# A change to a kernel

A Trainium2 kernel in raw Bass for eight cores. Each change is traced through the code before it is run; then its result is given, and at the end why.

## The inputs

From the reference program:

~~~python
D_MODEL = 2048
BATCH = 1
SEQ = 256
DEPTH = 1
DEC_BATCH = 8
DEC_SEQ = 4
PAST_LEN = 2048
PAGE_SIZE = 128
MIX_WIDTH = D_MODEL
N_HEADS = 8
QK_NOPE = 128
QK_ROPE = 64
QK_HEAD = QK_NOPE + QK_ROPE
V_HEAD = 128
ATTN_WIDTH = N_HEADS * V_HEAD
Q_LORA = 512
KV_LORA = 256
POOL_WIDTH = MIX_WIDTH - ATTN_WIDTH
POOL_WINDOWS = (2, 4, 8, 16)
N_POOL_GROUPS = len(POOL_WINDOWS)
POOL_GROUP = POOL_WIDTH // N_POOL_GROUPS
POOL_HIST = max(POOL_WINDOWS) - 1
IN_WIDTH = Q_LORA + KV_LORA + QK_ROPE + POOL_WIDTH
SPLITS = (Q_LORA, Q_LORA + KV_LORA, Q_LORA + KV_LORA + QK_ROPE)
D_FF = ((8 * D_MODEL + 3 * 256 - 1) // (3 * 256)) * 256
ROPE_THETA = 10000.0
EPS = 1e-6
Q_BLOCK = 128
SCALE = QK_HEAD ** -0.5
kernel_name = "hymba_mla_multiscale_pool_adaln_step"
~~~

The reference program's inputs, by name, type and shape, before any split over the cores:

~~~text
x_prompt: float32 [1, 256, 2048]
x_sample: float32 [8, 4, 2048]
cache_kv_latent: float32 [1, 160, 128, 256]
cache_k_rope: float32 [1, 160, 128, 64]
state_pool: float32 [1, 8, 15, 1024]
page_table: int32 [8, 16]
c_prompt: float32 [1, 2048]
c_sample: float32 [8, 2048]
w_mod: float32 [1, 2048, 12288]
b_mod: float32 [1, 12288]
norm1: float32 [1, 2048]
w_in: float32 [1, 2048, 1856]
q_a_norm: float32 [1, 512]
w_q_b: float32 [1, 512, 1536]
kv_a_norm: float32 [1, 256]
w_kv_b: float32 [1, 256, 2048]
q_norm_nope: float32 [1, 128]
q_norm_rope: float32 [1, 32]
k_norm_nope: float32 [1, 128]
k_norm_rope: float32 [1, 32]
w_pool: float32 [1, 4, 256, 256]
b_pool: float32 [1, 4, 256]
pool_scale: float32 [1, 1024]
w_out: float32 [1, 2048, 2048]
norm2: float32 [1, 2048]
w_gate: float32 [1, 2048, 5632]
w_up: float32 [1, 2048, 5632]
w_down: float32 [1, 5632, 2048]
~~~

## The kernel

This version passes the check below. Parts that the changes do not touch are left out, as marked.

~~~python
from contextlib import ExitStack
import numpy as np
import concourse.bass as bass
from concourse import mybir
P = 128
F32 = mybir.dt.float32
I32 = mybir.dt.int32
ALU = mybir.AluOpType
ACT = mybir.ActivationFunctionType
AX = mybir.AxisListType.X
NCORES = 8
EPS = 1e-6
ROPE_THETA = 10000.0
POOL_WINDOWS = (2, 4, 8, 16)
NEG = -1e30
SLOTS = 9
SLOT = 2048
TABLES = ("bmodT", "vecT", "gqk", "kv_gain", "cosA", "sinA", "mask", "selg", "fold")
HALF_AT = 64
class Chain:
    def __init__(self, eng, sem):
        self.eng, self.sem, self.n = eng, sem, 0
    def link(self, ins):
        ins.then_inc(self.sem, 1)
        self.n += 1
        self.eng.wait_ge(self.sem, self.n)
def hybrid_step(nc, t, o):
    KD, XC = t["xT"].shape[1:]
    D = KD * P
    T = o["y"].shape[0]
    HIST, PW = t["hist"].shape
    NT = HIST - o["hist"].shape[0]
    NO = T - NT
    TE = T + HIST
    S = XC - NT
    KVL = t["wk"].shape[1] * P
    CW = t["cache"].shape[1]
    RP = CW - KVL
    HALF = RP // 2
    NPG = t["pages"].shape[1]
    PAST = NPG * P
    QL = t["w_in"].shape[1] - PW - CW
    KQ, KL, KU = QL // P, KVL // P, PW // P
    H = t["wk"].shape[2] // P
    QKH = 3 * t["w_q_b"].shape[3] // H
    NOPE = QKH - RP
    FF = t["w_down"].shape[0]
    SCALE = float(QKH) ** -0.5
    NG = 6
    KT = S // P
    NKEY = NPG + KT + 1
    R = H * NT
    HG = P // NO
    EG = H // HG
    BLK = 512
    ZKV, ZU = QL, QL + KVL + RP
    FCH = [(c, min(1024, FF - c)) for c in range(0, FF, 1024)]
    assert KD == 16 and T <= HALF_AT and TE <= HALF_AT and KL == 2 and NOPE == P and QL == BLK and PW == 2 * BLK and D == 4 * BLK
    assert KT == 2 and EG == 2 and R == 32 and NPG == 16 and QKH * H == 3 * BLK
    with ExitStack() as ctx:
        sem = lambda name: ctx.enter_context(nc.semaphore(name))
        base = (nc.sbuf_base + 63) // 64 * 64
        top = [base]
        def region(nbytes):
            at = top[0]
            top[0] += (nbytes + 31) // 32 * 32
            assert top[0] <= nc.sbuf_usable_end, (top[0], nc.sbuf_usable_end)
            return at
        def sb(name, shape, dt=F32, at=None):
            n = int(np.prod(shape[1:])) * 4
            return nc.alloc_sbuf_tensor_at(name, shape, dt, offset=region(n) if at is None else at)
        ring = [sb(f"ring{s}", [P, SLOT]) for s in range(SLOTS)]
        RX = region(KD * XC * 4)
        RC = region(NPG * CW * 4)
        xT = sb("xT", [P, KD, XC], at=RX)
        cachetok = sb("cachetok", [P, NPG, CW], at=RC)
        RL = region(KL * PAST * 4)
        latT = sb("latT", [P, KL, PAST], at=RL)
        aT = sb("aT", [P, FF // P, HALF_AT], at=RL)
        krT = sb("krT", [RP, PAST])
        RW = region(KL * H * P * 4)
        wk = sb("wk", [P, KL, H * P], at=RW)
        ext = sb("ext", [P, PW])
        xtok = sb("xtok", [P, 2, BLK])
        RG = region(2 * 2 * XC * 4)
        xsq = [sb(f"xsq{j}", [P, 2, XC], at=RG + 2 * XC * 4 * j) for j in range(2)]
        g1tok = sb("g1tok", [P, 2, BLK], at=RG)
        RM = region(2 * BLK * 4)
        modrow = [sb(f"modrow{s}", [P, BLK], at=RM + BLK * 4 * s) for s in range(2)]
        xacc = sb("xacc", [P, 2, XC], at=RM)
        RQ = region(H * KVL * 4)
        sqk = sb("sqk", [P, H * P], at=RQ)
        wkT = sb("wkT", [P, H, KVL], at=RQ)
        modT = sb("modT", [P, 4, KD, 2])
        bgate = sb("bgate", [4, 2, BLK])
        cT = sb("cT", [P, KD, 2])
        cs = sb("cs", [P, KD, 32])
        ident = sb("ident", [P, P])
        ones = sb("ones", [P, P])
        NVEC = 2 * KD + KQ + 2 * KU
        widths = dict(zip(TABLES, (NG * KD, NVEC, 4, KVL, KT * HALF, KT * HALF, S, 4 * HALF_AT, P)))
        assert sum(widths.values()) == t["tables"].shape[1]
        tables = sb("tables", [P, t["tables"].shape[1]])
        ends = np.cumsum(list(widths.values())).tolist()
        bmodT, vecT, gqk, kvgain, cosA, sinA, mask, selg, fold = (tables[:, e - w:e] for e, w in zip(ends, widths.values()))
        cosA, sinA = (v.rearrange("p (j n) -> p j n", j=KT) for v in (cosA, sinA))
        selg = selg.rearrange("p (j n) -> p j n", j=4)
        norm1T, norm2T = vecT[:, 0:KD], vecT[:, KD:2 * KD]
        qaT = vecT[:, 2 * KD:2 * KD + KQ]
        bpoolT, pscaleT = vecT[:, 2 * KD + KQ:2 * KD + KQ + KU], vecT[:, 2 * KD + KQ + KU:NVEC]
        cosO, sinO = sb("cosO", [T, 1, HALF]), sb("sinO", [T, 1, HALF])
        newmask = sb("newmask", [R, NT])
        cpool = sb("cpool", [TE + HIST, 4, T])
        onehot = sb("onehot", [4, 4, HALF_AT])
        esel = sb("esel", [H, EG, P])
        pages = sb("pages", [P, NPG], I32)
        lane = sb("lane", [P, NPG], I32)
        idx = sb("idx", [P, NPG], I32)
        rx = sb("rx", [P, XC])
        rk = sb("rk", [P, NKEY, H])
        krs = sb("krs", [P, NKEY])
        rkexp = sb("rkexp", [P, NPG, R])
        rkexpN = sb("rkexpN", [NT, R])
        stz = sb("stz", [P, 4])
# ... lines 125 to 140 left out
        PTN = sb("PTN", [NT, R])
# ... lines 142 to 145 left out
        ss1 = sb("ss1", [P, 1])
        rn2 = sb("rn2", [P, 1])
        dn = sb("dn", [P, P])
        qtok = sb("qtok", [T, H, QKH], at=RX)
        sqq = sb("sqq", [T, H * QKH], at=RX + 6144)
        rope_t = [sb(f"rope_t{j}", [P, H, HALF], at=RX + 12288 + 1024 * j) for j in range(4)]
        sS = sb("sS", [R, PAST + NT], at=RX)
        rkBs = sb("rkBs", [P, BLK], at=RX + 8256)
        PTS = sb("PTS", [P, NPG, R], at=RX + 12352)
        dgP = sb("dgP", [P, EG, P], at=RX + 14400)
        junk = sb("junk", [P, 2, BLK], at=RX)
        assert 12288 + 4096 <= KD * XC * 4 and 14400 + EG * P * 4 <= KD * XC * 4
        sP = sb("sP", [P, EG, S], at=RW)
        rkBp = sb("rkBp", [P, EG, S], at=RW + 2048)
        PTP = sb("PTP", [P, KT, EG * P], at=RW + 4096)
        h2T = sb("h2T", [P, KD, HALF_AT], at=RC)
        sg = sb("sg", [P, BLK], at=RC + 4096)
        act_t = [sb(f"act_t{j}", [P, BLK], at=RC + 6144 + 2048 * j) for j in range(2)]
        assert 6144 + 4096 <= NPG * CW * 4
        g2tok = sb("g2tok", [P, 2, BLK], at=RW)
        pair = [ctx.enter_context(nc.psum_tensor(f"pair{i}", [P, 2, BLK], F32)) for i in range(4)]
        B = [pair[i // 2][:, i % 2, :] for i in range(8)]
        slot_full = [sem(f"slot_full{s}") for s in range(SLOTS)]
        page_full = [sem(f"page_full{j}") for j in range(NPG)]
        names = """c_loaded pages_loaded x_loaded ident_loaded wk_loaded small_loaded tile_used idx_ready ones_ready cs_zero st_ready cs_ready x_sq x_added x_turned
            xtok_ready x_ss rx_ms rx_sd x_normed cache_turned cache_T kn_done kn_sq kn_red modrow_ready mod_turned mod_out a1_ready h_dve h_act kv_ready
            z_ss z_ms z_sd cq_ready dq_ready u_ready lat_ready lat_turned latTn_ready krTn_ready rk_ms rk_sd rkexp_ready rkn_ready pool_diff dT_ready
            mixP_ready qc_turned cqT_ready qtok_ready q_roped q_sq q_ms q_sd q_normed q_turned qnT_ready qr_ready wk_turned wkT_ready qabs_done qabs_act
            qabs_dve rkT_turned rkT_ready sn_done s_done rkB_ready s_scaled mS_ready pS_ready dgS_ready pS_turned PTS_ready PTN_ready olS_done olS_ready
            sp_done rkBp_ready mP_ready pP_ready dgP_ready pP_turned PTP_ready olP_done olP_ready mixA_ready x1_ready x1_ss folded n2_ms n2_sd dn_ready
            x1_turned h2_ready silu_ready act_ready act_turned aT_ready y_ready dve_chain act_chain stored stored_h1 caches_stored""".split()
        s = {n: sem(n) for n in names}
        stream, END = [], {}
        def slot_view(n, *dims):
            v = ring[n % SLOTS][:, 0:int(np.prod(dims))]
            if len(dims) == 2:
                v = v.rearrange("p (a b) -> p a b", a=dims[0])
            return v
        def feed(src, *dims, ends=None):
            if len(src.shape) == 3:
                src = src.rearrange("p a b -> p (a b)")
            stream.append((src, dims))
            if ends:
                END[ends] = len(stream)
        rows = lambda w, k, c0, c1: w[k * P:(k + 1) * P, c0:c1]
        w_mod, w_in, w_out, w_down = t["w_mod"], t["w_in"], t["w_out"], t["w_down"]
        MOD_ORDER = (0, 1, 3, 4, 2, 5)
        WOUT_ORDER = [*range(H, KD), *range(H)]
        AT_X = 2
        MODS = (1, 1, 2, 3) + (2, 3) * 5 + (2, 2)
        Z_MODS = 14
        TURN = [next(j + 1 for j in range(NPG) if sum(MODS[:j + 1]) >= KD * (i + 1)) for i in range(2)]
        assert len(MODS) == NPG and TURN[0] > AT_X and TURN[1] < NPG and 3 * KD <= sum(MODS) + Z_MODS < 4 * KD
        GAPS = dict(start=2, pool=2, qc=2, lat=2, kn16=2, kn17=2, kn18=2, wkturn=2, qturn=2, qabs=4, s=4, sp=4, spb=4, pts=4, ptp=3,
# ... lines 200 to 202 left out
        def feed_mods(n):
            for _ in range(n):
                i, k = divmod(mod_at[0], KD)
                g = MOD_ORDER[i]
                feed(w_mod[g, k], D, ends=f"mod{i}" if k == KD - 1 else None)
                mod_at[0] += 1
        def feed_gaps(*names):
            for name in names:
                feed_mods(GAPS[name])
        feed_mods(sum(MODS))
        for k in range(KD):
            feed(rows(w_in, k, 0, w_in.shape[1]), w_in.shape[1], ends="z")
            feed_mods(k < Z_MODS)
        feed_gaps("start", "pool")
        feed(t["w_pool"], 8, PW // 4, ends="pool")
        feed_gaps("qc", "lat")
        for c in range(3):
            feed(t["w_q_b"][c], KQ, BLK, ends=f"q{c}")
        feed_gaps("kn16", "kn17", "kn18", "wkturn", "qturn")
        feed_gaps("qabs", "s", "sp", "spb", "pts", "ptp", "olat")
        feed(t["wv"], KL, H * P, ends="heads")
        feed_gaps("heads")
        for k in WOUT_ORDER:
            feed(rows(w_out, k, 0, D), D, ends="wout")
        for i, (c0, n) in enumerate(FCH):
            kk = SLOT // n
            for q in range(KD // kk):
                for name in ("w_gate", "w_up"):
                    feed(t[name][c0 * KD // SLOT + q], kk, n, ends=f"ff{i}")
        WHOLE, ALL = FF // P - 2, FF // P
        for k in range(WHOLE):
            feed(rows(w_down, k, 0, D), D)
        for a in range(2):
            for k in range(WHOLE, ALL):
                feed(rows(w_down, k, a * D // 2, (a + 1) * D // 2), D // 2, ends=f"down{a}")
        block = ctx.enter_context(nc.Block())
        def bcast(ap, n):
            return ap.unsqueeze(len(ap.shape)).to_broadcast(list(ap.shape) + [n])
        halves = ((0, slice(0, T)), (1, slice(HALF_AT, HALF_AT + T)))
        heads = range(H)
        y = o["y"].rearrange("n (a h c) -> n a h c", a=2, h=2)
        SMALL = dict(tables=tables, bgate=bgate, cosO=cosO, sinO=sinO, newmask=newmask, cpool=cpool, onehot=onehot, esel=esel)
        N_SMALL = len(SMALL) + 1
        @block.sync
        def _(sp):
            sp.dma_start(pages[:, :], t["pages"]).then_inc(s["pages_loaded"], 16)
            sp.dma_start(lane[:, :], t["lane"]).then_inc(s["pages_loaded"], 16)
            for n, (src, dims) in enumerate(stream):
                if n >= SLOTS:
                    sp.wait_ge(s["tile_used"], n - SLOTS + 1)
                sp.dma_start(ring[n % SLOTS][:, 0:int(np.prod(dims))], src).then_inc(slot_full[n % SLOTS], 16)
            for a in range(2):
                sp.wait_ge(s["y_ready"], a + 1)
                sp.dma_start(y[:, a, 0], xtok[0:T, a, :]).then_inc(s["stored"], 16)
            sp.wait_ge(s["stored"], 16 * 2)
            sp.wait_ge(s["stored_h1"], 16 * 2)
            sp.wait_ge(s["caches_stored"], 16 * 6)
        @block.gpsimd
        def _(pool):
            pool.memset(cs[:, :, :], 0.0).then_inc(s["cs_zero"], 1)
            pool.memset(ones[:, :], 1.0).then_inc(s["ones_ready"], 1)
            pool.memset(rk[:, :, :], 1.0)
            pool.memset(krs[:, :], 1.0)
            pool.memset(stz[:, :], 1.0)
            pool.memset(mixT[:, :, :], 0.0).then_inc(s["st_ready"], 1)
            pool.wait_ge(s["idx_ready"], 1)
            for j in range(NPG):
                pool.indirect_dma_start(out=cachetok[:, j, :], out_offset=None, in_=t["cache"],
                                        in_offset=bass.IndirectOffsetOnAxis(ap=idx[:, j:j + 1], axis=0)).then_inc(page_full[j], 16)
            for n, dst in SMALL.items():
                pool.dma_start(dst[tuple(slice(None) for _ in dst.shape)], t[n]).then_inc(s["small_loaded"], 16)
            pool.dma_start(ext[TE:TE + HIST, :], t["hist"]).then_inc(s["small_loaded"], 16)
            pool.dma_start(o["hist"], t["hist"][NT:HIST, :]).then_inc(s["caches_stored"], 16)
            pool.wait_ge(s["u_ready"], 1)
            pool.dma_start(o["u"], ext[0:T, :]).then_inc(s["caches_stored"], 16)
            pool.wait_ge(s["lat_ready"], 1)
            pool.dma_start(o["lat_p"], lattok[0:NO, 0, 0:KVL]).then_inc(s["caches_stored"], 16)
            pool.dma_start(o["kr_p"], lattok[0:NO, 0, KVL:CW]).then_inc(s["caches_stored"], 16)
            pool.dma_start(o["lat_s"], latnew[:, 0:KVL]).then_inc(s["caches_stored"], 16)
            pool.dma_start(o["kr_s"], latnew[:, KVL:CW]).then_inc(s["caches_stored"], 16)
        @block.scalar
        def _(act):
            ch = Chain(act, s["act_chain"])
            act.dma_start(cT[:, :, :], t["cT"]).then_inc(s["c_loaded"], 16)
            act.dma_start(ident[:, :], t["ident"]).then_inc(s["ident_loaded"], 16)
            act.dma_start(wk[:, :, :], t["wk"]).then_inc(s["wk_loaded"], 16)
            for q in range(2):
                act.dma_start(xT[:, q * KD // 2:(q + 1) * KD // 2, :], t["xT"][:, q * KD // 2:(q + 1) * KD // 2, :]).then_inc(s["x_loaded"], 16)
            act.wait_ge(s["c_loaded"], 16)
            act.wait_ge(s["cs_zero"], 1)
            act.activation(cs[:, :, 0:2], cT[:, :, :], ACT.Silu).then_inc(s["cs_ready"], 1)
            def cache_lat(j):
                act.wait_ge(s["cache_turned"], j + 1)
                act.activation(latT[:, :, j * P:(j + 1) * P], B[j % 2][:, 0:KVL].rearrange("p (k n) -> p k n", k=KL), ACT.Copy)
                act.activation(krT[:, j * P:(j + 1) * P], B[j % 2][0:RP, KVL:KVL + P], ACT.Copy).then_inc(s["cache_T"], 1)
            def key_squares(j, n=P):
                act.wait_ge(s["kn_done"], j + 1)
                if j:
                    act.wait_ge(s["kn_red"], j)
                act.activation(sqk[0:n, :].rearrange("p (a n) -> p a n", a=2), pair[1][0:n, :, :], ACT.Square).then_inc(s["kn_sq"], 1)
            def mod_row(i):
                act.wait_ge(s["tile_used"], END[f"mod{i}"])
                if i >= 2:
                    act.wait_ge(s["mod_turned"], i - 1)
                act.activation(modrow[i % 2][:, :], B[6 + i % 2], ACT.Copy).then_inc(s["modrow_ready"], 1)
            cache_lat(0)
            for j in range(NPG):
                if j == AT_X:
                    act.wait_ge(s["x_loaded"], 32)
                    for b in range(KD // 2):
                        if b >= 2:
                            act.wait_ge(s["x_added"], b - 1)
                        act.activation(xsq[b % 2][:, :, :], xT[:, 2 * b:2 * b + 2, :], ACT.Square).then_inc(s["x_sq"], 1)
                    act.wait_ge(s["rx_ms"], 1)
                    act.activation(rx[:, :], rx[:, :], ACT.Sqrt).then_inc(s["rx_sd"], 1)
# ... lines 318 to 331 left out
            act.activation(rk[:, 0:NPG, :], rk[:, 0:NPG, :], ACT.Sqrt).then_inc(s["rk_sd"], 1)
            act.wait_ge(s["tile_used"], END["z"])
            act.wait_ge(s["kn_red"], NPG)
            act.activation(cq[:, :], B[0][0:T, :], ACT.Copy).then_inc(s["cq_ready"], 1)
# ... lines 336 to 351 left out
            for c in range(3):
                act.wait_ge(s["tile_used"], END[f"q{c}"])
                for h, rs in halves:
                    c0 = c * BLK + h * BLK // 2
# ... lines 356 to 366 left out
            def wkT_out(half):
                act.wait_ge(s["wk_turned"], half + 1)
                act.wait_ge(s["kn_red"], NKEY)
                act.activation(wkT[:, 4 * half:4 * half + 4, :].rearrange("p (a h) n -> p a (h n)", a=2), pair[1][:, :, :], ACT.Copy).then_inc(s["wkT_ready"], 1)
# ... lines 371 to 397 left out
            act.activation(olat[:, :, :, NT:T].rearrange("p k h n -> p (k h) n"), B[1].rearrange("p (a n) -> p a n", n=NO), ACT.Copy).then_inc(s["olP_ready"], 1)
            act.wait_ge(s["tile_used"], END["heads"])
            act.activation(mixT[:, 0:H, 0:T], B[0][:, 0:H * T].rearrange("p (h n) -> p h n", h=H), ACT.Copy).then_inc(s["mixA_ready"], 1)
            mod_row(5)
            act.wait_ge(s["x1_ready"], 1)
            act.activation(junk[:, :, :], xtok[:, :, :], ACT.Square, accum_out=ss1[:, 0:1]).then_inc(s["x1_ss"], 1)
            act.wait_ge(s["n2_ms"], 1)
            act.activation(rn2[:, :], rn2[:, :], ACT.Sqrt).then_inc(s["n2_sd"], 1)
            def act_out(c):
                c0, n = FCH[c]
                act.wait_ge(s["act_turned"], c + 1)
                nb = n // 2 // P
                dst = aT[:, c0 // P:(c0 + n) // P, :].rearrange("p (h b) n -> p b h n", h=2)
                act.activation(dst, B[c % 2][:, 0:nb * P].rearrange("p (b h n) -> p b h n", b=nb, h=2), ACT.Copy).then_inc(s["aT_ready"], 1)
            for c, (c0, n) in enumerate(FCH):
                if c:
                    act_out(c - 1)
                    act.wait_ge(s["act_ready"], c)
                act.wait_ge(s["tile_used"], END[f"ff{c}"])
                act.activation(sg[:, 0:n // 2], B[4 + 2 * (c % 2)][:, 0:n // 2], ACT.Silu).then_inc(s["silu_ready"], 1)
            act_out(len(FCH) - 1)
            for a in range(2):
                act.wait_ge(s["y_ready"], a + 1)
                act.dma_start(y[:, a, 1], xtok[HALF_AT:HALF_AT + T, a, :]).then_inc(s["stored_h1"], 16)
        @block.vector
        def _(dve):
            ch = Chain(dve, s["dve_chain"])
            dve.wait_ge(s["pages_loaded"], 32)
            ch.link(dve.tensor_scalar(idx[:, :], pages[:, :], P, None, ALU.mult))
            dve.tensor_tensor(idx[:, :], idx[:, :], lane[:, :], ALU.add).then_inc(s["idx_ready"], 1)
            def key_sums(j, n=P):
                dve.wait_ge(s["kn_sq"], j + 1)
                if j == NPG:
                    dve.wait_ge(s["st_ready"], 1)
                dve.tensor_reduce(rk[0:n, j, :], sqk[0:n, :].rearrange("p (h d) -> p h d", h=H), AX, ALU.add).then_inc(s["kn_red"], 1)
            def mod_out(i):
                dve.wait_ge(s["mod_turned"], i + 1)
                g = MOD_ORDER[i]
                for j in range(4):
                    src = B[5].rearrange("p (b q) -> p b q", b=4)[:, :, 32 * j:32 * j + 2]
                    ins = dve.tensor_tensor(modT[:, i, 4 * j:4 * j + 4, :], src, bcast(bmodT[:, g * KD + 4 * j:g * KD + 4 * j + 4], 2), ALU.add)
                ins.then_inc(s["mod_out"], 1)
            def gate_out(i, dst, a):
                dve.wait_ge(s["mod_turned"], i)
                dve.tensor_copy(dst[:, a, :], B[5]).then_inc(s["mod_out"], 1)
            def modulate_x():
                dve.wait_ge(s["mod_out"], 2)
                dve.scalar_tensor_tensor(out=modT[:, 1, :, :], in0=modT[:, 1, :, :], scalar=1.0, in1=bcast(norm1T, 2),
                                         op0=ALU.add, op1=ALU.mult).then_inc(s["a1_ready"], 1)
                dve.wait_ge(s["a1_ready"], 1)
                dve.wait_ge(s["x_normed"], 1)
                own = lambda i: modT[:, i, :, 1:2].to_broadcast([P, KD, NT])
                ch.link(dve.tensor_tensor(xT[:, :, 0:NT], xT[:, :, 0:NT], own(1), ALU.mult))
                dve.tensor_tensor(xT[:, :, 0:NT], xT[:, :, 0:NT], own(0), ALU.add)
                for k in range(0, KD, 2):
                    ins = dve.tensor_scalar(xT[:, k, NT:XC], xT[:, k, NT:XC], modT[:, 1, k, 0:1], modT[:, 0, k, 0:1], ALU.mult, ALU.add)
                ins.then_inc(s["h_dve"], 1)
            dve.wait_ge(s["st_ready"], 1)
            for j in range(NPG):
                if j == AT_X:
                    dve.wait_ge(s["x_sq"], 1)
                    dve.tensor_copy(xacc[:, :, :], xsq[0][:, :, :]).then_inc(s["x_added"], 1)
                    for b in range(1, KD // 2):
                        dve.wait_ge(s["x_sq"], b + 1)
                        dve.wait_ge(s["x_added"], b)
                        dve.tensor_tensor(xacc[:, :, :], xacc[:, :, :], xsq[b % 2][:, :, :], ALU.add).then_inc(s["x_added"], 1)
                    dve.wait_ge(s["x_ss"], 1)
                    dve.tensor_scalar(rx[:, :], B[7][:, 0:XC], 1.0 / D, EPS, ALU.mult, ALU.add).then_inc(s["rx_ms"], 1)
                    dve.wait_ge(s["x_turned"], 1)
                    dve.tensor_copy(xtok[:, :, :], pair[2][:, :, :]).then_inc(s["xtok_ready"], 1)
                    dve.wait_ge(s["rx_sd"], 1)
# ... lines 469 to 472 left out
                if j == TURN[0]:
                    dve.wait_ge(s["small_loaded"], 16 * N_SMALL)
                    mod_out(0)
                if j == TURN[1]:
                    mod_out(1)
                    modulate_x()
            def key_norms(a, b):
                r = rk[:, a:b, :]
                ch.link(dve.tensor_tensor(r, r, bcast(krs[:, a:b], H), ALU.add))
                dve.tensor_scalar(r, r, 1.0 / QKH, EPS, ALU.mult, ALU.add).then_inc(s["rk_ms"], 1)
# ... lines 483 to 491 left out
            ch.link(dve.scalar_tensor_tensor(out=gqk[:, 0:2], in0=gqk[:, 0:2], scalar=SCALE, in1=gqk[:, 2:4], op0=ALU.mult, op1=ALU.mult))
            dve.wait_ge(s["tile_used"], END["z"])
            for j in range(KT):
                dve.tensor_copy(lattok[:, j, :], B[2 + j][:, 0:CW])
# ... lines 496 to 500 left out
            ch.link(dve.reciprocal(stz[:, :], stz[:, :]))
            dve.tensor_scalar(dq[:, :], ident[0:T, 0:T], stz[0:T, 0:1], None, ALU.mult).then_inc(s["dq_ready"], 1)
            def rope(x, c, sn, out):
                n, a = x.shape[0], x.shape[1]
                x1, x2 = x[:, :, 0:HALF], x[:, :, HALF:RP]
                r = [rope_t[q][0:n, 0:a, :] for q in range(4)]
                for q, (u, v) in enumerate(((x1, c), (x2, sn), (x1, sn), (x2, c))):
                    ins = dve.tensor_tensor(r[q], u, v, ALU.mult)
                ch.link(ins)
                dve.tensor_tensor(out[:, :, 0:HALF], r[0], r[1], ALU.subtract)
                return dve.tensor_tensor(out[:, :, HALF:RP], r[2], r[3], ALU.add)
# ... lines 512 to 519 left out
            dve.tensor_tensor(cqT[:, :, :], B[4][:, 0:KQ * T].rearrange("p (k n) -> p k n", k=KQ), bcast(qaT, T), ALU.mult).then_inc(s["cqT_ready"], 1)
            dve.wait_ge(s["tile_used"], END["pool"])
            mp = mixT[:, H:H + KU, 0:T]
            ch.link(dve.tensor_tensor(mp, B[1][:, 0:KU * T].rearrange("p (m n) -> p m n", m=KU), bcast(bpoolT, T), ALU.add))
# ... lines 524 to 552 left out
            src = B[1][0:RP, 0:H * T].rearrange("p (h n) -> p h n", h=H)
            dve.tensor_scalar(qrS[:, :, :], src[:, :, 0:NT], gqk[0:RP, 1:2], None, ALU.mult)
            dve.tensor_scalar(qrP[:, :, :], src[:, :, NT:T], gqk[0:RP, 1:2], None, ALU.mult).then_inc(s["qr_ready"], 1)
            dve.wait_ge(s["qabs_done"], 1)
            src = B[2][:, 0:H * T].rearrange("p (h n) -> p h n", h=H)
# ... lines 558 to 569 left out
            ch.link(dve.tensor_reduce(mS[:, 0:1], sS[:, :], AX, ALU.max))
            dve.tensor_scalar(mS[:, 0:1], mS[:, 0:1], -1.0, None, ALU.mult).then_inc(s["mS_ready"], 1)
            dve.wait_ge(s["rkBp_ready"], 1)
            fl = lambda x: x[:, :, :].rearrange("p e n -> p (e n)")
            ch.link(dve.tensor_tensor(fl(sP), B[0], fl(rkBp), ALU.mult))
            ch.link(dve.tensor_tensor(sP[:, :, :], sP[:, :, :], mask[:, :].unsqueeze(1).to_broadcast([P, EG, S]), ALU.add))
            ch.link(dve.tensor_reduce(mP[:, :], sP[:, :, :], AX, ALU.max))
            dve.tensor_scalar(mP[:, :], mP[:, :], -1.0, None, ALU.mult).then_inc(s["mP_ready"], 1)
            dve.wait_ge(s["pS_ready"], 1)
            ch.link(dve.reciprocal(dS[:, 0:1], dS[:, 0:1]))
            dve.tensor_scalar(dgS[:, :], ident[0:R, 0:R], dS[:, 0:1], None, ALU.mult).then_inc(s["dgS_ready"], 1)
            dve.wait_ge(s["pP_ready"], 1)
            ch.link(dve.reciprocal(dP[:, :], dP[:, :]))
            for e in range(EG):
                ins = dve.tensor_scalar(dgP[:, e, :], ident[:, :], dP[:, e:e + 1], None, ALU.mult)
            ins.then_inc(s["dgP_ready"], 1)
            dve.wait_ge(s["pS_turned"], 1)
# ... lines 587 to 595 left out
            dve.wait_ge(s["mod_out"], 8)
            dve.wait_ge(s["tile_used"], END["wout"])
            tmp = sqk[:, :].rearrange("p (a n) -> p a n", a=2)
            ch.link(dve.tensor_tensor(tmp, pair[1][:, :, :], g1tok[:, :, :], ALU.mult))
# ... lines 600 to 603 left out
            ch.link(dve.reciprocal(rn2[:, :], rn2[:, :]))
            dve.tensor_scalar(dn[:, :], ident[:, :], rn2[:, 0:1], None, ALU.mult).then_inc(s["dn_ready"], 1)
            for a in range(2):
                dve.wait_ge(s["x1_turned"], a + 1)
# ... lines 608 to 620 left out
            for a in range(2):
                dve.wait_ge(s["tile_used"], END[f"down{a}"])
                ch.link(dve.tensor_tensor(tmp[:, a, :], pair[1][:, a, :], g2tok[:, a, :], ALU.mult))
                dve.tensor_tensor(xtok[:, a, :], xtok[:, a, :], tmp[:, a, :], ALU.add).then_inc(s["y_ready"], 1)
        @block.tensor
        def _(pe):
            tile = [0]
            def take(*dims):
                n = tile[0]
                pe.wait_ge(slot_full[n % SLOTS], 16 * (n // SLOTS + 1))
                assert stream[n][1] == dims, (n, stream[n][1], dims)
                tile[0] += 1
                return slot_view(n, *dims)
            mod = [0]
            def mods_(n):
                for _ in range(n):
                    i, k = divmod(mod[0], KD)
                    w = take(D)
                    if k == 0 and i == 1:
                        pe.wait_ge(s["rx_ms"], 1)
                    if k == 0 and i >= 2:
                        pe.wait_ge(s["modrow_ready"], i - 1)
                    for j in range(4):
                        ins = pe.matmul(B[6 + i % 2][32 * j:32 * j + 32, :], cs[:, k, :], w[:, j * BLK:(j + 1) * BLK],
                                        start=(k == 0), stop=(k == KD - 1), tile_position=(0, 32 * j))
                    ins.then_inc(s["tile_used"], 1)
                    mod[0] += 1
            gap = lambda name: mods_(GAPS[name])
            def mod_turn(i):
                pe.wait_ge(s["modrow_ready"], i + 1)
                if i:
                    pe.wait_ge(s["mod_out"], i)
                else:
                    pe.wait_ge(s["xtok_ready"], 1)
                for b in range(4):
                    ins = pe.transpose(B[5][:, b * P:(b + 1) * P], modrow[i % 2][:, b * P:(b + 1) * P], ident[:, :])
                ins.then_inc(s["mod_turned"], 1)
            def gate_rows(i, n, a):
                pe.wait_ge(s["modrow_ready"], i + 1)
                pe.wait_ge(s["mod_out"], n - 1)
                for h, r in halves:
                    j = 2 * a + h
                    out = B[5][h * HALF_AT:(h + 1) * HALF_AT, :]
                    pe.matmul(out, selg[:, j, :], modrow[i % 2][:, :], start=True, stop=False)
                    ins = pe.matmul(out, onehot[:, j, :], bgate[:, i - 4, :], start=False, stop=True)
                ins.then_inc(s["mod_turned"], 1)
            def cache_turn(j):
                pe.wait_ge(page_full[j], 16)
                if j >= 2:
                    pe.wait_ge(s["cache_T"], j - 1)
                for k in range(KL):
                    pe.transpose(B[j % 2][:, k * P:(k + 1) * P], cachetok[:, j, k * P:(k + 1) * P], ident[:, :])
                pe.transpose(B[j % 2][0:RP, KVL:KVL + P], cachetok[:, j, KVL:CW], ident[:, :]).then_inc(s["cache_turned"], 1)
            def key_heads(j, lat, n=P):
                if j:
                    pe.wait_ge(s["kn_sq"], j)
                for a in range(2):
                    for k in range(KL):
                        ins = pe.matmul(pair[1][0:n, a, :], lat(k), wk[:, k, a * BLK:(a + 1) * BLK], start=(k == 0), stop=(k == KL - 1))
                ins.then_inc(s["kn_done"], 1)
            pe.wait_ge(s["cs_ready"], 1)
            mods_(MODS[0])
            pe.wait_ge(s["ident_loaded"], 16)
            cache_turn(0)
            pe.wait_ge(s["wk_loaded"], 16)
            for j in range(NPG):
                if j:
                    mods_(MODS[j])
                if j == AT_X:
                    pe.wait_ge(s["x_loaded"], 32)
                    for k in range(KD):
                        a, h, b = k // 8, k // 4 % 2, k % 4
                        ins = pe.matmul(pair[2][h * HALF_AT:(h + 1) * HALF_AT, a, b * P:(b + 1) * P], xT[:, k, 0:HALF_AT], ident[:, :], start=True, stop=True)
                    ins.then_inc(s["x_turned"], 1)
                if j == TURN[0]:
                    mod_turn(0)
                if j == TURN[1]:
                    mod_turn(1)
                if j + 1 < NPG:
                    cache_turn(j + 1)
                pe.wait_ge(s["cache_T"], j + 1)
                key_heads(j, lambda k: latT[:, k, j * P:(j + 1) * P])
                if j == AT_X:
                    pe.wait_ge(s["ones_ready"], 1)
                    pe.wait_ge(s["x_added"], KD // 2)
                    for i in range(2):
                        ins = pe.matmul(B[7][:, 0:XC], ones[:, :], xacc[:, i, :], start=(i == 0), stop=(i == 1))
# ... lines 708 to 711 left out
            for k in range(KD):
# ... lines 713 to 716 left out
                for j in range(KT):
                    ins = pe.matmul(B[2 + j][:, 0:CW], xT[:, k, NT + j * P:NT + (j + 1) * P], w[:, ZKV:ZKV + CW], start=(k == 0), stop=(k == KD - 1))
                ins.then_inc(s["tile_used"], 1)
                mods_(k < Z_MODS)
            gap("start")
            pe.wait_ge(s["u_ready"], 1)
            pe.wait_ge(s["small_loaded"], 16 * N_SMALL)
            pe.wait_ge(s["cq_ready"], 1)
            for m in range(KU):
                ins = pe.matmul(B[0][:, m * T:(m + 1) * T], ext[0:TE + HIST, m * P:(m + 1) * P], cpool[:, m // 2, :], start=True, stop=True)
            ins.then_inc(s["pool_diff"], 1)
            gap("pool")
            mod_turn(2)
            pe.wait_ge(s["dq_ready"], 1)
            for k in range(KQ):
                ins = pe.matmul(B[4][:, k * T:(k + 1) * T], cq[:, k * P:(k + 1) * P], dq[:, :], start=True, stop=True)
            ins.then_inc(s["qc_turned"], 1)
            wp = take(8, PW // 4)
            pe.wait_ge(s["dT_ready"], 1)
            pe.wait_ge(s["lat_ready"], 1)
            for m in range(KU):
                g, e = divmod(m, 2)
                for k in range(2):
                    ins = pe.matmul(B[1][:, m * T:(m + 1) * T], wp[:, 2 * g + k, e * P:(e + 1) * P], dT[:, 2 * g + k, :], start=(k == 0), stop=(k == 1))
            ins.then_inc(s["tile_used"], 1)
            gap("qc")
            for k in range(KL):
                for j in range(KT):
                    pe.transpose(B[2][:, k * S + j * P:k * S + (j + 1) * P], lattok[:, j, k * P:(k + 1) * P], ident[:, :])
            for j in range(KT):
                pe.transpose(B[3][0:RP, j * P:(j + 1) * P], lattok[:, j, KVL:CW], ident[:, :])
            for k in range(KL):
                pe.transpose(B[3][:, S + k * NT:S + (k + 1) * NT], latnew[:, k * P:(k + 1) * P], ident[0:NT, 0:NT])
            pe.transpose(B[3][0:RP, S + KL * NT:S + (KL + 1) * NT], latnew[:, KVL:CW], ident[0:NT, 0:NT]).then_inc(s["lat_turned"], 1)
            gap("lat")
            pe.wait_ge(s["cqT_ready"], 1)
            pe.wait_ge(s["mixP_ready"], 1)
            for c in range(3):
                w = take(KQ, BLK)
                for k in range(KQ):
                    for h in range(2):
                        ins = pe.matmul(B[(0, 1, 4)[c]][h * HALF_AT:h * HALF_AT + T, 0:BLK // 2], cqT[:, k, :], w[:, k, h * BLK // 2:(h + 1) * BLK // 2],
                                        start=(k == 0), stop=(k == KQ - 1))
                ins.then_inc(s["tile_used"], 1)
            pe.wait_ge(s["latTn_ready"], 1)
            pe.wait_ge(s["krTn_ready"], 1)
# ... lines 763 to 766 left out
            def wk_turn(half):
                for h in range(4):
                    for k in range(KL):
                        c0 = (4 * half + h) * P
                        ins = pe.transpose(pair[1][:, h // 2, (2 * (h % 2) + k) * P:(2 * (h % 2) + k + 1) * P], wk[:, k, c0:c0 + P], ident[:, :])
                ins.then_inc(s["wk_turned"], 1)
            pe.wait_ge(s["kn_sq"], NKEY)
# ... lines 774 to 776 left out
            for h in heads:
                pe.transpose(B[0][:, h * T:(h + 1) * T], qtok[:, h, 0:NOPE], ident[0:T, 0:T])
            for h in heads:
                ins = pe.transpose(B[1][0:RP, h * T:(h + 1) * T], qtok[:, h, NOPE:QKH], ident[0:T, 0:T])
            ins.then_inc(s["q_turned"], 1)
            pe.wait_ge(s["wkT_ready"], 1)
# ... lines 783 to 786 left out
            for k in range(KL):
                for h in heads:
                    ins = pe.matmul(B[(4, 2)[k]][:, h * T:(h + 1) * T], wkT[:, h, k * P:(k + 1) * P], qnT[:, h * T:(h + 1) * T], start=True, stop=True)
            ins.then_inc(s["qabs_done"], 1)
            pe.wait_ge(s["rkn_ready"], 1)
            for j in range(KT):
                ins = pe.matmul(B[3][0:H, j * P:(j + 1) * P], rk[:, NPG + j, :], ident[:, :], start=True, stop=True)
            ins.then_inc(s["rkT_turned"], 1)
            gap("qabs")
# ... lines 796 to 799 left out
            def scores(out, q, qr_, lat, kr):
                for k in range(KL):
                    pe.matmul(out, q(k), lat(k), start=(k == 0), stop=False)
                return pe.matmul(out, qr_, kr, start=False, stop=True)
            qS = lambda k: flat(qabsS[:, k, :, :])
            scores(B[4][0:R, 0:NT], qS, flat(qrS[:, :, :]), lambda k: latTn[:, k, S:S + NT], krTn[:, S:S + NT])
            pe.matmul(B[4][0:R, 8:8 + NT], rkexpN[:, :], ident[0:NT, 0:NT], start=True, stop=True).then_inc(s["sn_done"], 1)
            pe.wait_ge(s["rkexp_ready"], 1)
            pe.wait_ge(s["rkT_ready"], 1)
# ... lines 809 to 813 left out
            for j in [b * 4 + i for i in range(4) for b in range(4)]:
                b = j // 4
                ins = pe.matmul(B[2][block_of(b)[0], (j % 4) * P:(j % 4 + 1) * P], rkexp[:, j, :], ident[:, :], start=True, stop=True, tile_position=(0, b * R))
            ins.then_inc(s["s_done"], 1)
            mod_turn(3)
            gap("s")
            for e in range(EG):
                pe.wait_ge(s["s_scaled"], 4)
                hs = slice(e * HG, (e + 1) * HG)
                scores(B[0][:, e * S:(e + 1) * S], lambda k: flat(qabsP[:, k, hs, :]), flat(qrP[:, hs, :]), lambda k: latTn[:, k, 0:S], krTn[:, 0:S])
            gap("sp")
            for e in range(EG):
                ins = pe.matmul(B[1][:, e * S:(e + 1) * S], esel[:, e, :], rkT[:, :], start=True, stop=True)
            ins.then_inc(s["sp_done"], 1)
            gap("spb")
            pe.wait_ge(s["dgS_ready"], 1)
            pe.wait_ge(s["rkB_ready"], 1)
            for j in range(NPG):
                pe.matmul(B[2][:, j * R:(j + 1) * R], sS[:, j * P:(j + 1) * P], dgS[:, :], start=True, stop=True)
            pe.matmul(B[3][0:NT, 0:R], sS[:, PAST:PAST + NT], dgS[:, :], start=True, stop=True).then_inc(s["pS_turned"], 1)
            gate_rows(4, 5, 0)
            gap("pts")
            pe.wait_ge(s["dgP_ready"], 1)
            for j in range(KT):
                for e in range(EG):
                    ins = pe.matmul(B[0][:, (j * EG + e) * P:(j * EG + e + 1) * P], sP[:, e, j * P:(j + 1) * P], dgP[:, e, :], start=True, stop=True)
            ins.then_inc(s["pP_turned"], 1)
            gate_rows(4, 6, 1)
# ... lines 842 to 859 left out
            for h in heads:
                for k in range(KL):
                    ins = pe.matmul(B[0][:, h * T:(h + 1) * T], wv[:, k, h * P:(h + 1) * P], olat[:, k, h, :], start=(k == 0), stop=(k == KL - 1))
            ins.then_inc(s["tile_used"], 1)
            gap("heads")
            def rows_of(x, first):
                return x if first else x[:, 0:T]
            def blocks(x, w, first, last):
                lhsT, M = rows_of(x, first), HALF_AT if first else T
                for j in range(4):
                    a, h = divmod(j, 2)
                    ins = pe.matmul(pair[1][h * HALF_AT:h * HALF_AT + M, a, :], lhsT, w[:, j * BLK:(j + 1) * BLK], start=first, stop=last)
                return ins
            for n, k in enumerate(WOUT_ORDER):
# ... lines 874 to 876 left out
                ins = blocks(mixT[:, k, :], w, n == 0, n == KD - 1)
                ins.then_inc(s["tile_used"], 1)
                if n in (3, 6):
                    gate_rows(5, 7 + (n == 6), int(n == 6))
            pe.wait_ge(s["x1_ss"], 1)
            pe.matmul(B[4][:, 0:1], fold[:, :], ss1[:, 0:1], start=True, stop=True).then_inc(s["folded"], 1)
            pe.wait_ge(s["dn_ready"], 1)
            for a in range(2):
# ... lines 885 to 887 left out
            def act_turn(c):
                c0, n = FCH[c]
                pe.wait_ge(s["act_ready"], c + 1)
                if c >= 2:
                    pe.wait_ge(s["aT_ready"], c - 1)
                for b in range(n // 2 // P):
                    ins = pe.transpose(B[c % 2][:, b * P:(b + 1) * P], act_t[c % 2][:, b * P:(b + 1) * P], ident[:, :])
                ins.then_inc(s["act_turned"], 1)
            for c, (c0, n) in enumerate(FCH):
# ... lines 897 to 901 left out
                for q in range(KD // kk):
                    for bank in (4, 5):
# ... lines 904 to 906 left out
                        for i in range(kk):
                            k = q * kk + i
                            for h in range(2):
                                out = B[bank + 2 * (c % 2)][h * HALF_AT:h * HALF_AT + (T if k else HALF_AT), 0:w_]
                                ins = pe.matmul(out, rows_of(h2T[:, k, :], k == 0), w[:, i, h * w_:(h + 1) * w_], start=(k == 0), stop=(k == KD - 1))
                        ins.then_inc(s["tile_used"], 1)
                    if c and q == 1:
                        act_turn(c - 1)
            for k in range(WHOLE):
# ... lines 916 to 918 left out
                pe.wait_ge(s["aT_ready"], next(i + 1 for i, (c0, n) in enumerate(FCH) if k * P < c0 + n))
                blocks(aT[:, k, :], w, k == 0, False).then_inc(s["tile_used"], 1)
            for a in range(2):
                for k in range(WHOLE, ALL):
                    w = take(D // 2)
                    for h in range(2):
                        ins = pe.matmul(pair[1][h * HALF_AT:h * HALF_AT + T, a, :], aT[:, k, 0:T], w[:, h * BLK:(h + 1) * BLK], start=False, stop=(k == ALL - 1))
                    ins.then_inc(s["tile_used"], 1)
            assert tile[0] == len(stream)
def _order(core, S, NO, HIST):
    p0 = core * NO
    near = [*range(p0, p0 + NO), *((p0 - HIST + i) % S for i in range(HIST))]
    return near + [i for i in range(S) if i not in set(near)]
def _tables(core, S, NO, NT, HIST, past, RP, H, NPG):
    T, TE = NO + NT, NO + NT + HIST
    inv = np.float32(1.0) / (ROPE_THETA ** (np.arange(0, RP, 2) / RP)).astype(np.float32)
    def angles(pos):
        return (np.asarray(pos, np.float32)[:, None] * inv).astype(np.float32).astype(np.float64)
# ... lines 937 to 973 left out
def kernel(**inputs):
# ... lines 975 to 978 left out
    _, S, D = a["x_prompt"].shape
    NB, NT = a["x_sample"].shape[:2]
    NO = S // NCORES
    _, NPHYS, PAGE, KVL = a["cache_kv_latent"].shape
    RP = a["cache_k_rope"].shape[3]
    HIST, PW = a["state_pool"].shape[2:]
    NPG = a["page_table"].shape[1]
    NOPE = a["q_norm_nope"].shape[1]
    H = a["w_q_b"].shape[2] // (NOPE + RP)
    KD, KL = D // P, KVL // P
# ... lines 989 to 1009 left out
    for core in range(NCORES):
# ... lines 1011 to 1019 left out
    T = NO + NT
    outs = {"y": (T, D), "lat_p": (NO, KVL), "kr_p": (NO, RP), "lat_s": (NT, KVL), "kr_s": (NT, RP), "u": (T, PW), "hist": (HIST - NT, PW)}
    nc = _bacc.Bacc("TRN2", target_bir_lowering=False, num_devices=NCORES)
    t = {n[3:]: nc.dram_tensor(n, v.shape, mybir.dt.from_np(v.dtype), kind="ExternalInput").ap() for n, v in in_maps[0].items()}
    o = {n: nc.dram_tensor(f"out_{n}", sh, F32, kind="ExternalOutput").ap() for n, sh in outs.items()}
# ... lines 1025 to 1033 left out
~~~

## The check

Each version is built for the chip and then run in the instruction-level simulator with its race detector on. The run must end, and the outputs must be finite and agree with the reference within bounds. A version can fail by a data race, a semaphore race, a deadlock, NaN or inf, wrong values, a read of memory that it has not written, or a refusal by the build. The simulator fills memory that was never written with NaN and refuses most reads of bytes that still belong to an earlier tile. The race detector takes semaphore waits and drains, with what follows from them, as order. Queue order serves between TensorE's matmuls and transposes, except in the row-tile case below; on another engine it does not order a compute instruction's write after an earlier compute instruction's read, whatever the distance. It also counts as data races, when nothing orders them, two engines on one PSUM bank and 32-partition quadrant, reads included; two matmuls from different row tiles of one tiling mode into one bank and quadrant; and two Pool instructions in which different Q7 cores both read or both write the same 16 partitions, the cores being counted from each operand's start partition. A wait on an engine's compute instruction covers its earlier compute instructions. Most reads of SBUF or PSUM bytes last written under another tensor's name are refused, padding included.

## Change 1, to the kernel above

~~~diff
--- before.py
+++ after.py
@@ -97,6 +97,8 @@
         cs = sb("cs", [P, KD, 32])
         ident = sb("ident", [P, P])
         ones = sb("ones", [P, P])
+        colno = sb("colno", [P, P], at=RM)
+        rowno = sb("rowno", [P, 1], at=RM + P * 4)
         NVEC = 2 * KD + KQ + 2 * KU
         widths = dict(zip(TABLES, (NG * KD, NVEC, 4, KVL, KT * HALF, KT * HALF, S, 4 * HALF_AT, P)))
         assert sum(widths.values()) == t["tables"].shape[1]
@@ -167,7 +169,7 @@
         B = [pair[i // 2][:, i % 2, :] for i in range(8)]
         slot_full = [sem(f"slot_full{s}") for s in range(SLOTS)]
         page_full = [sem(f"page_full{j}") for j in range(NPG)]
-        names = """c_loaded pages_loaded x_loaded ident_loaded wk_loaded small_loaded tile_used idx_ready ones_ready cs_zero st_ready cs_ready x_sq x_added x_turned
+        names = """c_loaded pages_loaded x_loaded numbered ident_ready wk_loaded small_loaded tile_used idx_ready ones_ready cs_zero st_ready cs_ready x_sq x_added x_turned
             xtok_ready x_ss rx_ms rx_sd x_normed cache_turned cache_T kn_done kn_sq kn_red modrow_ready mod_turned mod_out a1_ready h_dve h_act kv_ready
             z_ss z_ms z_sd cq_ready dq_ready u_ready lat_ready lat_turned latTn_ready krTn_ready rk_ms rk_sd rkexp_ready rkn_ready pool_diff dT_ready
             mixP_ready qc_turned cqT_ready qtok_ready q_roped q_sq q_ms q_sd q_normed q_turned qnT_ready qr_ready wk_turned wkT_ready qabs_done qabs_act
@@ -245,9 +247,9 @@
         N_SMALL = len(SMALL) + 1
         @block.sync
         def _(sp):
-            sp.dma_start(pages[:, :], t["pages"]).then_inc(s["pages_loaded"], 16)
-            sp.dma_start(lane[:, :], t["lane"]).then_inc(s["pages_loaded"], 16)
             for n, (src, dims) in enumerate(stream):
+                if n == 1:
+                    sp.dma_start(pages[:, :], t["pages"]).then_inc(s["pages_loaded"], 16)
                 if n >= SLOTS:
                     sp.wait_ge(s["tile_used"], n - SLOTS + 1)
                 sp.dma_start(ring[n % SLOTS][:, 0:int(np.prod(dims))], src).then_inc(slot_full[n % SLOTS], 16)
@@ -259,6 +261,9 @@
             sp.wait_ge(s["caches_stored"], 16 * 6)
         @block.gpsimd
         def _(pool):
+            pool.iota(lane[:, :], pattern=[[0, NPG]], base=0, channel_multiplier=1)
+            pool.iota(colno[:, :], pattern=[[1, P]], base=0, channel_multiplier=0, allow_small_or_imprecise_dtypes=True)
+            pool.iota(rowno[:, :], pattern=[[0, 1]], base=0, channel_multiplier=1, allow_small_or_imprecise_dtypes=True).then_inc(s["numbered"], 1)
             pool.memset(cs[:, :, :], 0.0).then_inc(s["cs_zero"], 1)
             pool.memset(ones[:, :], 1.0).then_inc(s["ones_ready"], 1)
             pool.memset(rk[:, :, :], 1.0)
@@ -284,7 +289,6 @@
         def _(act):
             ch = Chain(act, s["act_chain"])
             act.dma_start(cT[:, :, :], t["cT"]).then_inc(s["c_loaded"], 16)
-            act.dma_start(ident[:, :], t["ident"]).then_inc(s["ident_loaded"], 16)
             act.dma_start(wk[:, :, :], t["wk"]).then_inc(s["wk_loaded"], 16)
             for q in range(2):
                 act.dma_start(xT[:, q * KD // 2:(q + 1) * KD // 2, :], t["xT"][:, q * KD // 2:(q + 1) * KD // 2, :]).then_inc(s["x_loaded"], 16)
@@ -422,7 +426,9 @@
         @block.vector
         def _(dve):
             ch = Chain(dve, s["dve_chain"])
-            dve.wait_ge(s["pages_loaded"], 32)
+            dve.wait_ge(s["numbered"], 1)
+            dve.tensor_scalar(ident[:, :], colno[:, :], rowno[:, 0:1], None, ALU.is_equal).then_inc(s["ident_ready"], 1)
+            dve.wait_ge(s["pages_loaded"], 16)
             ch.link(dve.tensor_scalar(idx[:, :], pages[:, :], P, None, ALU.mult))
             dve.tensor_tensor(idx[:, :], idx[:, :], lane[:, :], ALU.add).then_inc(s["idx_ready"], 1)
             def key_sums(j, n=P):
@@ -680,7 +686,7 @@
                 ins.then_inc(s["kn_done"], 1)
             pe.wait_ge(s["cs_ready"], 1)
             mods_(MODS[0])
-            pe.wait_ge(s["ident_loaded"], 16)
+            pe.wait_ge(s["ident_ready"], 1)
             cache_turn(0)
             pe.wait_ge(s["wk_loaded"], 16)
             for j in range(NPG):
~~~

### Trace

1. The diff, hunk by hunk.
 - Allocation: new `colno` [128,128] F32 at `RM` and `rowno` [128,1] F32 at `RM + 512`.
 - Names: `ident_loaded` goes; `numbered` and `ident_ready` come.
 - sync: the load of `lane` goes; the load of `pages` moves into the stream loop at `n == 1`.
 - gpsimd: three iotas at the head write `lane`, `colno` and `rowno`; the last increments `numbered`.
 - scalar: the DMA of `ident` goes.
 - vector: waits for `numbered`, builds `ident` with `is_equal`, increments `ident_ready`; the `pages_loaded` wait drops from 32 to 16.
 - tensor: the first wait on `ident` becomes `ident_ready` at 1.

2. Space and bounds. `RM = region(2 * BLK * 4)` holds 4096 bytes per partition. `colno` takes bytes 0..511 and `rowno` bytes 512..515, both inside the region. `at=` bypasses `region`, so `top` does not move. `RM` is assigned above the new lines. Offsets are multiples of 4, as the Trainium skill's SBUF page requires of fp32 operands.

3. Who else owns those bytes? `modrow[0]` is RM+0..2047 and `modrow[1]` RM+2048..4095. With S = 256 and NT = 4, XC = 260, so `xacc` is 2·260·4 = 2080 bytes from RM. Both `xacc` and `modrow[0]` therefore overwrite `colno` and `rowno`. The reader of the new names is one VectorE instruction, the `is_equal`.

4. Can the VectorE write of `xacc` overtake the VectorE read of `colno`? Queue order does not count for a write after a read here. The write is `dve.tensor_copy(xacc...)` at j = 2, behind `dve.wait_ge(s["x_sq"], 1)`. ScalarE increments `x_sq` at j = 2, after `cache_lat(0)`, which waits `cache_turned >= 1`. That comes from PE's `cache_turn(0)`, which follows `pe.wait_ge(s["ident_ready"], 1)`, incremented by the `is_equal` itself. The chain is is_equal → ident_ready → PE transpose → cache_turned → ScalarE → x_sq → `xacc` write. Semaphores close every cross-engine hop, so the write is ordered.

5. The same question for `modrow[0]`, written by ScalarE in `mod_row(0)`. Its call site is in the omitted lines 318–331 or thereabouts, but inside or after the loop that follows the printed `cache_lat(0)`. Prefix sums of MODS are 1, 2, 4, 7, 9, 12, 14, 17, so TURN[0] = 8. ScalarE has already waited for `cache_turned >= 1`, which lies behind `ident_ready`. The later writes are further down the same queue behind that wait.

6. Are later reads at RM under the right name? `xacc` is written in full, [P,2,260], before its adds and the ones-matmul. `modrow[i % 2][:, :]` is written in full before each transpose. No later line reads `colno` or `rowno`.

7. The writes before the first reads of the new names. Pool runs lane, colno, rowno in order, and `numbered` sits on the third. VectorE waits `numbered >= 1`, and a wait on an engine's compute instruction covers its earlier compute instructions. All three outputs are complete when `is_equal` starts. `lane` is read later by `tensor_tensor(idx, idx, lane)`, behind the same wait; `idx` itself is linked through `ch`.

8. Pool against Pool: the three iotas and the memsets go to different buffers, and each starts at partition 0, so core k has 16k..16k+15 in each. No pair has two cores on one 16-partition slice, and no Pool instruction reads another's output at that point.

9. Values. `colno[p, c] = c` from `[[1, P]]` with multiplier 0; `rowno[p] = p` from multiplier 1. Both stay at or below 127, exact in fp32. `is_equal` gives 1.0 on c = p and 0.0 elsewhere: p = 0 has its one at column 0, p = 64 at 64, p = 127 at 127. `lane[p, j] = p` as int32, from step 0 over 16 columns. `idx = pages*128 + lane` then picks row p of a page. The host's old `lane` array is in the omitted part of `_tables`; the arithmetic with `pages * P` and 128-row pages fits p.

10. Operand legality. Iota is listed for GpSimd by the Trainium skill, and its outputs are in SBUF. The low-precision flag is given for the two fp32 iotas; `lane` is int32. `rowno[:, 0:1]` is a [P,1] fp32 pointer scalar, and the other input is one tensor, so VectorE's two-input quadrant hazard does not arise; all starts are partition 0.

11. Semaphore counts. `pages_loaded` now has one DMA of 16 and one wait at 16, so there is no partial count of two transfers. `numbered` and `ident_ready` each have one increment and a wait at 1. One semaphore net is added, on top of 9 + 16 + a little over a hundred. Printed lines hold no remaining `ident_loaded`; any use in omitted lines cannot be seen.

12. Could the move of `pages` stall? `n == 1` is below SLOTS = 9, so the DMA goes out after tile 0 with no wait before it. The stream has far more than two tiles, so the branch fires exactly once. VectorE needs `numbered` (Pool waits for nothing before it) and then `pages_loaded`. Pool waits `idx_ready` after its memsets, then gathers. PE needs `cs_ready` (from `cs_zero`, later on Pool but unconditional) and `ident_ready`. No cycle appears.

13. All other readers of `ident`. PE's reads all follow its `ident_ready` wait. VectorE's printed reads (`dq`, `dgS`, `dgP`, `dn`) come long after waits on PE work, such as `tile_used`, that itself follows `ident_ready`. `ident` is written once, so no later write can collide.

14. Weighing. The riskiest new access is the scratch placed at RM, shared with `xacc` and `modrow`; `pe.wait_ge(s["ident_ready"], 1)` before `cache_turn(0)`, with the waits on `cache_turned` and `x_sq`, orders the reuse. What remains is an unseen host `lane` meaning or a builder rule on iota. The forecast is that the version passes.

Verdict before the run: it passes the check (chance of passing: 90 in 100).

### Result

The version passed the check. It also gave the right result on a Trainium2 chip.

## Why change 1 passed

A near version failed with a data race:

~~~text
RaceCondition: Single-core race (core 0)
WRITE(wk_63) without proper synchronization with prior op READ(colno_80) which is DVE instruction #1, but this WRITE is only synchronized with DVE instructions through #0. The current op is SDMA packets on HWDGE queue of Activation (qActDynamicHW) engines 0,1,2,3,4,5,6,7,8,9,10,11,12,13,14,15 (#1 on engine 0).
[cut]
~~~

From that version to this one:

~~~diff
--- before.py
+++ after.py
@@ -98,6 +98,6 @@
         ident = sb("ident", [P, P])
         ones = sb("ones", [P, P])
-        colno = sb("colno", [P, P], at=RW)
-        rowno = sb("rowno", [P, 1], at=RW + P * 4)
+        colno = sb("colno", [P, P], at=RM)
+        rowno = sb("rowno", [P, 1], at=RM + P * 4)
         NVEC = 2 * KD + KQ + 2 * KU
         widths = dict(zip(TABLES, (NG * KD, NVEC, 4, KVL, KT * HALF, KT * HALF, S, 4 * HALF_AT, P)))
~~~

The riskiest edit places scratch at `RM`, whose bytes later belong to `xacc` and `modrow`. `colno` and `rowno` take bytes 0 to 515 of its 4096. Their one reader is the `is_equal` on VectorE, which increments `ident_ready`.

Every later writer of those bytes stands behind that increment. PE executes `pe.wait_ge(s["ident_ready"], 1)` before `cache_turn(0)`. ScalarE waits for `cache_turned` in `cache_lat(0)` before the squares that raise `x_sq`, and VectorE waits for `x_sq` before writing `xacc`. The `mod_row` copy waits for `tile_used` at `END["mod0"]`, 16, and all but the first of those tiles follow the PE wait.

The near version placed both buffers at `RW`, where `wk` lives. ScalarE issues `act.dma_start(wk[:, :, :], t["wk"])` with no wait before it. The message names that pair: WRITE(wk_63), SDMA packets on the Activation queue, against READ(colno_80), DVE instruction #1. `at=RM` moves the scratch off `wk`.

The deciding rule, from the task's check and seen in the message, is that a write into reused bytes needs a path of semaphore waits or drains from the compute instruction that last reads the old contents.

The trace in hindsight. Step 4 decided it: the chain from `is_equal` through `ident_ready`, `cache_turned` and `x_sq` to the `xacc` write. Step 5 placed the `mod_row(0)` call by guess in left-out lines; the printed `tile_used` wait at 16 inside `mod_row` closes it without that. Steps 9 and 11 left open the host's `lane` contents and any hidden use of `ident_loaded`; the pass settles both in effect, along with the iota legality of step 10.

To carry over. When scratch for an early setup step is placed over a region that later buffers own, list every later writer of those bytes, DMAs issued at the head of a queue included, and find the wait that puts each behind the scratch's last read.
